# A change to a kernel

A Trainium2 kernel in raw Bass. Each change is traced through the code before it is run; then its result is given, and at the end why.

## The inputs

From the reference program:

~~~python
D_MODEL = 1024
BATCH = 1
SEQ = 256
DEPTH = 2
CHUNK = 64
N_A_LAYERS = DEPTH // 2
N_B_LAYERS = DEPTH - N_A_LAYERS
MIX_WIDTH = D_MODEL
MEM_TOKENS = 256
MEM_HEADS = 4
MEM_WIDTH = D_MODEL // 4
MEM_HEAD_DIM = MEM_WIDTH // MEM_HEADS
A_WIDTH = MIX_WIDTH - MEM_WIDTH
A_HEADS = 4
A_HEAD_DIM = A_WIDTH // A_HEADS
A_CONV = 4
B_HEAD_DIM = 64
B_HEADS = A_WIDTH // B_HEAD_DIM
B_WIDTH = B_HEADS * B_HEAD_DIM
BAND_CHUNKS = 9
BAND = BAND_CHUNKS * CHUNK
KV_PAD = BAND - CHUNK
MAX_REL = 128
REL_SIZE = MAX_REL + CHUNK
D_FF = ((8 * D_MODEL // 3 + 127) // 128) * 128
FFN_CONV = 3
A_IN = 4 * A_WIDTH + 2 * A_HEADS + MEM_WIDTH
B_IN = B_WIDTH + MEM_WIDTH
EPS = 1e-6
D_FF_2 = 2816
N_NORMS = 6
HEAD_DIM = 64
CONV_CH = 512
CONV_K = 31
SWA_HQ = 8
SWA_HKV = 2
SWA_G = SWA_HQ // SWA_HKV
WINDOW = 128
BLK = 128
FOX_H = 16
AB_IN = 2 * CONV_CH + SWA_HQ * HEAD_DIM + 2 * SWA_HKV * HEAD_DIM
AB_OUT = CONV_CH + SWA_HQ * HEAD_DIM
FOX_IN = 3 * FOX_H * HEAD_DIM + FOX_H
NEG = -1e30
def setup_inputs(seed=0):
    out = dict(first_inputs(seed))
    for name, value in second_inputs(seed + 1).items():
        if name != "x":
            out[name + "_2"] = value
    return out
def setup_inputs(seed=0):
    import zlib
    import numpy as np
    out = dict(_drawn_inputs(seed))
    spreads = {}
    factors = {'a_conv_b': 5.126, 'ffn_conv_b': 3.146, 'conv_ln_b_2': 3.628}
    for name, (base, spread) in spreads.items():
        noise = np.random.default_rng([zlib.crc32(name.encode()), seed]).standard_normal(out[name].shape)
        drawn = base * np.exp(spread * noise) if base else spread * noise
        out[name] = __import__('jax').numpy.asarray(drawn.astype(out[name].dtype))
    for name, factor in factors.items():
        out[name] = (out[name] * factor).astype(out[name].dtype)
    return out
~~~

## The kernel

This version passes the check below. Parts that the changes do not touch are left out, as marked.

~~~python
from contextlib import ExitStack
import concourse.bass as bass
from concourse import mybir
F32 = mybir.dt.float32
F32R = mybir.dt.float32r
BF16 = mybir.dt.bfloat16
ALU = mybir.AluOpType
ACT = mybir.ActivationFunctionType
AXX = mybir.AxisListType.X
P = 128
D = 1024
NCH = D // P
SEQ = 256
NTB = SEQ // P
HALF = 512
RING = 10
SLOTE = 1056
# ... lines 18 to 23 left out
A_WIDTH = 768
A_HEADS = 4
A_DH = A_WIDTH // A_HEADS
ACH = A_WIDTH // P
VA = A_DH + 1
DH = 64
B_HEADS = 12
REL = 192
CHUNK = 64
MEM_HEADS = 4
# ... lines 34 to 41 left out
CAUSAL = 3 * P
GATES = 2 * A_HEADS
# ... lines 44 to 53 stand in the diff
    GROUPS[("ffn", f)] = (FFN_AT[f], 4, 512)
def gate_slots(f, s):
    return FFN_AT[f] + 4 + 6 * (s - 1)
def down_slots(f, s):
# ... lines 58 to 74 stand in the diff
POST = 4
FINAL = EV[1]
FREED = {}
def count_releases():
    n = 0
    for name in ORDER:
# ... lines 81 to 85 left out
        if name[0] == "ffn":
            for s in range(1, STEPS):
                for part in range(2):
                    t = gate_slots(name[1], s) + 2 * part
# ... lines 90 to 100 stand in the diff
            [down_slots(name, s) + k for s in range(STEPS) for k in range(2)]
        for t in slots[:-1]:
# ... lines 103 to 112 left out
C_MIX, C_FFN, C_KV, C_FINAL, C_ACW, C_ACB, C_AHG = 0, 16, 32, 40, 48, 96, 108
C_NG2, C_LNG, C_LNB = 128, 224, 228
# ... lines 115 to 123 stand in the diff
    while left:
        n = min(left, P - at % P)
        out.append((at // P, at % P, n))
        at, left = at + n, left - n
    return out
# ... lines 129 to 139 stand in the diff
    return [(0, 256), (256, 512)] if kind.startswith("mem") else [(0, P), (P, CAUSAL)]
def build(nc, x, mem, norm_mix_g, norm_ffn_g, a_w_in, a_gate_b, a_conv_w, a_conv_b, a_head_g, a_w_out,
          kv_norm_g, w_kv, b_w_in, b_rel_bias, b_w_out, mem_w_kv, ffn_w_up, ffn_conv_w, ffn_conv_b,
# ... lines 143 to 146 left out
    with ctx:
# ... lines 148 to 152 left out
        with nc.sbuf_tensor("raw", [P, RING, SLOTE], F32) as raw:
# ... lines 154 to 156 left out
        act_parts = sb("act_parts", [P, 2, NCH, SEQ], F32R)
        with nc.sbuf_tensor("tk", [P, NTB, HALF], F32) as tk:
            pass
        hid_even = sb("hid_even", [P, 2, 2, SEQ], F32R)
        hid_odd = sb("hid_odd", [P, 2, 2, SEQ], F32R)
        rstd = sb("rstd", [P, SEQ])
        with nc.sbuf_tensor("post_g", [P, D], F32) as post_g:
            pass
        mem_out = sb("mem_out", [P, 2, MCH, SEQ], F32R)
        qk = sb("qk", [P, 16, SEQ])
# ... lines 167 to 173 left out
        ident = sb("ident", [P, P])
        mean_c = sb("mean_c", [P, P])
        turn8 = sb("turn8", [P, P])
# ... lines 177 to 196 left out
        rx = sb("rx", [P, NTB])
# ... lines 198 to 200 left out
        with nc.sbuf_tensor("rowf", [FOX_H, 2, CAUSAL], F32R) as rowf:
            pass
        misc = sb("misc", [P, 4 * CAUSAL])
        with nc.sbuf_tensor("aux", [P, B_HEADS * CAUSAL], F32) as aux:
# ... lines 205 to 214 left out
        relb = aux[:, :].rearrange("p (h k) -> p h k", h=B_HEADS)
# ... lines 216 to 226 left out
        qm = qk[:, 14:16, :]
        sqv = tk[:, :, :].rearrange("p b (c t) -> p (b c) t", c=2)
        rstd_c = qk[:, 5, :]
        def diag(j):
            if j < 16:
                return qk[:, 8 + j // 2, j % 2 * P:(j % 2 + 1) * P]
            if j < 30:
                at = (j - 16) // 7 * D + P + (j - 16) % 7 * P
# ... lines 235 to 245 left out
        def act_part(part, c, b):
            return act_parts[:, part, c, b * P:(b + 1) * P]
# ... lines 248 to 251 left out
        rstd2 = rstd[:, :].rearrange("p (a t) -> p a t", a=1).to_broadcast([P, 2, SEQ])
        def hid_whole(s, part):
            return (hid_odd if s % 2 else hid_even)[:, part, :, :]
        def hid_part(s, b, part):
            return hid_whole(s, part)[:, :, b * P:(b + 1) * P]
# ... lines 257 to 263 stand in the diff
            return 4 * NARROW if t in NARROW_SLOTS else 2 * HALF
        two = [ctx.enter_context(nc.psum_tensor(f"two{j}", [P, 1024], F32)) for j in range(4)]
        bank = [two[j // 2][:, j % 2 * 512:(j % 2 + 1) * 512] for j in range(8)]
        acc = [[bank[0], bank[1]], [bank[2], bank[3]]]
# ... lines 268 to 272 left out
        place, before = {}, {}
        for phase, ways in WAYS.items():
# ... lines 275 to 278 left out
        landed = [sem(f"landed{r}") for r in range(RING)]
        hi_done = sem("hi_done")
        lo_done = sem("lo_done")
        w_tm = sem("w_tm")
        w_dn = sem("w_dn")
        pj_full = [sem(f"pj_full{b}") for b in range(NTB)]
        pj_free = [sem(f"pj_free{b}") for b in range(NTB)]
        t_full = [sem(f"t_full{b}") for b in range(NTB)]
        t_free = [sem(f"t_free{b}") for b in range(NTB)]
        acc_full = sem("acc_full")
        xt_full = sem("xt_full")
        ah = sem("ah")
        al = sem("al")
# ... lines 292 to 294 left out
        std_x = sem("std_x")
        rx_done = sem("rx_done")
# ... lines 297 to 302 left out
        fp_full = sem("fp_full")
        fp_taken = sem("fp_taken")
        rstd_ps = sem("rstd_ps")
# ... lines 306 to 338 left out
        h_olo = sem("h_olo")
# ... lines 340 to 386 left out
        def cols(c0, c=0, n=1):
            return par[:, c0 + c:c0 + c + n]
        @block.sync
        def _(sp):
            def slot_free(t):
                if t < RING:
                    return
                kind, n = FREED[t - RING]
                sp.wait_ge({"tm": w_tm, "pj": pj_full[1], "gu": gu_full, "fp": fp_full, "dn": w_dn, "acc": acc_full}[kind], n)
            def by_rows(w):
                return w.rearrange("(k p) n -> p k n", p=P)
            def group(name, w, n0):
                a, ns, n = GROUPS[name]
                k, v = NCH // ns, by_rows(w)
                for i in range(ns):
                    slot_free(a + i)
                    sp.dma_start(raw[:, (a + i) % RING, 0:k * n].rearrange("p (k n) -> p k n", k=k),
                                 v[:, i * k:(i + 1) * k, n0:n0 + n]).then_inc(landed[(a + i) % RING], 16)
# ... lines 405 to 448 left out
            def load_relb():
                sp.wait_ge(acc_full, 4 * EV["a"] + 4)
                sp.wait_ge(tab_out, 16)
                sp.dma_start(relb[:, :, 0:P],
                             bass.AP(tensor=tab_dram.tensor, offset=P, ap=[[1, P], [512, B_HEADS], [1, P]])).then_inc(relb_in, 16)
# ... lines 454 to 463 stand in the diff
            for name, n0 in (("ABG", 512), ("ABU", 0), ("ABQ", 1024), ("ABK", 1536)):
                group(name, ab_w_in_2[0], n0)
            out_rows("swa", ab_w_out_2[0])
            def swap_keys():
                for b in range(NTB):
                    sp.wait_ge(t_free[b], TI["ABK"] + 1)
                sp.dma_start(kswap[0:64, :], qk[64:128, 4, :]).then_inc(kswap_in, 16)
                sp.dma_start(kswap[64:128, :], qk[0:64, 4, :]).then_inc(kswap_in, 16)
            swap_keys()
            ffn(3, ffn_w_gate_2[0, 1], 0, ffn_w_up_2[0, 1], 0, ffn_w_down_2[0, 1])
# ... lines 474 to 488 stand in the diff
                for half in range(2):
                    sp.wait_ge(x_upd, 4 * EV[5] + 2 * b + half + 1)
                    sp.dma_start(out[0, b * P:(b + 1) * P, half * HALF:(half + 1) * HALF],
                                 x_tok[:, b, half * HALF:(half + 1) * HALF]).then_inc(stored, 16)
            sp.wait_ge(stored, 16 * 4)
        @block.gpsimd
        def _(pool):
# ... lines 496 to 545 left out
            for h in range(A_HEADS):
                pool.wait_ge(ml_e, h + 1)
                ev = e_sb[:, h % 2, :].rearrange("p (a k) -> p a k", a=3)[:, 0:3:2, :]
                nc.gpsimd.affine_select(out=ev, in_=ev, compare_op=ALU.is_ge, fill=0.0, base=0,
# ... lines 550 to 563 stand in the diff
                    pool.wait_ge(h_max, PAIR0["swa"] + n - 1)
                for half in range(2):
                    slope = 2.0 ** (-8.0 * (2 * n + half + 1) / SWA_HQ)
                    nc.gpsimd.tensor_scalar(swab[:, n % 2, half * CAUSAL:(half + 1) * CAUSAL], dist[:, :],
                                            -slope * DH ** 0.5, None, ALU.mult).then_inc(swab_ready, 1)
# ... lines 569 to 587 left out
        def _(act):
            split = [0]
            def splits(upto):
                while split[0] <= min(upto, SLOTS - 1):
                    t = split[0]
                    act.wait_ge(landed[t % RING], LANDED[t])
                    n = slot_size(t)
                    nc.scalar.copy(w_hi[:, t % RING, 0:n], raw[:, t % RING, 0:n]).then_inc(hi_done, 1)
                    split[0] += 1
# ... lines 597 to 621 left out
            def normed_hi(key, b):
                idx, inst, ni, col = NORMS[key]
                for half in range(2):
                    act.wait_ge(xt_full, 4 * idx + 2 * b + half + 1)
                    for c in range(4 * half, 4 * half + 4):
                        nc.scalar.activation(act_part(0, c, b), acc[b][half][:, c % 4 * P:(c % 4 + 1) * P], ACT.Copy,
                                             scale=cols(col, c)).then_inc(ah, 1)
# ... lines 629 to 646 left out
            def rx_ready(key, b):
                act.wait_ge(rx_done, 2 * NORMS[key][2] + b + 1)
            def whole(name, b):
                act.wait_ge(pj_full[b], GI[name] + 1)
# ... lines 651 to 701 left out
            def to_tk(name, key, b, n=HALF, at=0):
                whole(name, b)
                rx_ready(key, b)
                return nc.scalar.activation(tk[:, b, 0:n], pj[b][:, at:at + n], ACT.Copy, scale=rx[:, b:b + 1])
            def to_values(b, at, lo, n):
                return nc.scalar.activation(vtok[:, b, at:at + n], pj[b][:, lo:lo + n], ACT.Copy, scale=rx[:, b:b + 1])
            def turned(name, dst, b, n):
                act.wait_ge(t_full[b], TI[name] + 1)
                nc.scalar.copy(dst, tb[b][:, 0:n * P].rearrange("p (k t) -> p k t", k=n)).then_inc(t_free[b], 1)
# ... lines 711 to 726 left out
            def pt_copy(phase, n):
                kind, _, _ = PAIRS[phase][n]
                g, w = PAIR0[phase] + n, width(kind)
                act.wait_ge(h_pt, g + 1)
                if g >= 2:
                    act.wait_ge(h_o, g - 1)
                nc.scalar.copy(pt_sb[:, g % 2, :].rearrange("p (a n) -> p a n", a=2)[:, :, 0:w],
                               place[g][:, :].rearrange("p (a n) -> p a n", a=2)[:, :, 0:w]).then_inc(h_ptc, 1)
            def o_hi(phase, n):
                g, (kind, _, c) = PAIR0[phase] + n, PAIRS[phase][n]
                act.wait_ge(h_o, g + 1)
                nc.scalar.copy(out_whole(kind, c, 0), place[g][:, 0:SEQ]).then_inc(h_ohi, 1)
# ... lines 739 to 816 left out
            exps("a_mem", 0)
# ... lines 818 to 824 left out
            exps("a_mem", 1)
# ... lines 826 to 873 left out
            for b in range(NTB):
                for c in range(ACH):
                    if c % 4 == 0:
                        act.wait_ge(ml_t, 2 * b + c // 4 + 1)
                    nc.scalar.activation(act_part(0, c, b), hm_turned(b, c), ACT.Copy, scale=cols(C_AHG, c)).then_inc(ml_yhi, 1)
            splits(45)
# ... lines 880 to 907 stand in the diff
            arrive(EV[1], 2, ACT.Silu)
            ffn(2, False)
# ... lines 910 to 975 left out
                exps("fox", 2 * m)
# ... lines 977 to 979 left out
                exps("fox", 2 * m + 1)
# ... lines 981 to 993 left out
        def _(dve):
            chain = [0]
            split = [0]
            def step(ins):
                chain[0] += 1
                ins.then_inc(dve_step, 1)
                dve.wait_ge(dve_step, chain[0])
            def splits(upto):
                while split[0] <= min(upto, SLOTS - 1):
                    t = split[0]
                    dve.wait_ge(hi_done, t + 1)
                    r, n = t % RING, slot_size(t)
                    nc.vector.tensor_tensor(w_lo[:, r, 0:n], raw[:, r, 0:n], w_hi[:, r, 0:n], ALU.subtract).then_inc(lo_done, 1)
                    split[0] += 1
# ... lines 1008 to 1010 left out
            def rx_ready(key, b):
                dve.wait_ge(rx_done, 2 * NORMS[key][2] + b + 1)
            def normed_lo(key, b):
                idx, inst, ni, col = NORMS[key]
                for half in range(2):
                    dve.wait_ge(ah, 16 * inst + 8 * b + 4 * half + 4)
                    for c in range(4 * half, 4 * half + 4):
                        nc.vector.scalar_tensor_tensor(out=act_part(1, c, b), in0=acc[b][half][:, c % 4 * P:(c % 4 + 1) * P],
                                                       scalar=cols(col, c), in1=act_part(0, c, b), op0=ALU.mult,
                                                       op1=ALU.subtract).then_inc(al, 1)
# ... lines 1021 to 1130 left out
            def turned(name, dst, b, at, n):
                dve.wait_ge(t_full[b], TI[name] + 1)
                return nc.vector.tensor_copy(dst[:, :, b * P:(b + 1) * P],
                                             tb[b][:, at * P:(at + n) * P].rearrange("p (k t) -> p k t", k=n))
# ... lines 1135 to 1181 left out
            def o_lo(phase, n):
                g, (kind, _, c) = PAIR0[phase] + n, PAIRS[phase][n]
                dve.wait_ge(h_ohi, g + 1)
                nc.vector.tensor_tensor(out_whole(kind, c, 1), place[g][:, 0:SEQ], out_whole(kind, c, 0), ALU.subtract).then_inc(h_olo, 1)
# ... lines 1186 to 1348 left out
            for b in range(NTB):
                for c in range(ACH):
                    if c % 4 == 0:
                        dve.wait_ge(ml_yhi, ACH * b + min(c + 4, ACH))
                    nc.vector.scalar_tensor_tensor(out=act_part(1, c, b), in0=hm_turned(b, c), scalar=cols(C_AHG, c),
                                                   in1=act_part(0, c, b), op0=ALU.mult, op1=ALU.subtract).then_inc(ml_ylo, 1)
            splits(45)
# ... lines 1356 to 1378 stand in the diff
            arrive(EV[1], 2)
            ffn(2, False)
            arrive(EV[2], "swa")
            def take_u(b):
                dve.wait_ge(pj_full[b], GI["ABU"] + 1)
# ... lines 1384 to 1387 left out
            def tap(c, j):
                src = apad[:, c, j:j + SEQ]
# ... lines 1390 to 1446 left out
            def f_sums():
                dve.wait_ge(gates_c, 2)
                nc.vector.tensor_scalar(c_sb[:, :, :], st[:, 64:64 + NTB * FOX_H].rearrange("p (b h) -> p b h", b=2), DH ** 0.5,
                                        None, ALU.mult).then_inc(gates_a, 1)
            def f_rows():
                dve.wait_ge(gates_t, 2)
                nc.vector.tensor_copy(pick[:, :], ident[0:FOX_H, 0:FOX_H])
                step(nc.vector.tensor_scalar(rowc[:, :], st[0:FOX_H, SEQ:2 * SEQ], -1.0, None, ALU.mult))
                nc.vector.tensor_copy(rowf[:, 0, 0:P], rowc[:, 0:P])
# ... lines 1456 to 1465 stand in the diff
            take_fvb(0)
            splits(430)
# ... lines 1468 to 1470 left out
            sigmoid_end(2, FOX_H, 0)
            splits(432)
# ... lines 1473 to 1481 stand in the diff
                    o_lo("fox", 2 * m - 2)
                splits(t + 6)
                scores("fox", 2 * m)
                if m:
# ... lines 1486 to 1499 stand in the diff
            arrive(EV["fox"], 5)
            ffn(5, False)
# ... lines 1502 to 1504 left out
        def _(pe):
            def mm(dst, a, w, start, stop):
                return nc.tensor.matmul(dst, a, w, start=start, stop=stop, skip_group_check=True)
            def slot_ready(t):
                pe.wait_ge(lo_done, t + 1)
            def whole_slot(t, k):
                n = slot_size(t) // k
                return [w[:, t % RING, 0:k * n].rearrange("p (k n) -> p k n", k=k) for w in (w_hi, w_lo)]
            def project(name, b):
# ... lines 1514 to 1517 left out
                for k in range(NCH):
# ... lines 1519 to 1521 left out
                    hi, lo = whole_slot(t, per)
# ... lines 1523 to 1549 left out
            def turn(name, b, n, src=None):
                pe.wait_ge(pj_free[b], GI[name] + 1)
                if TI[name]:
                    pe.wait_ge(t_free[b], TI[name])
                src = tk[:, b, :] if src is None else src
                for c in range(n):
                    ins = nc.tensor.transpose(tb[b][:, c * P:(c + 1) * P], src[:, c * P:(c + 1) * P], ident[:, :])
                ins.then_inc(t_full[b], 1)
            def turn_x(key, b):
                idx = NORMS[key][0]
                for half in range(2):
# ... lines 1561 to 1565 left out
                        pe.wait_ge(x_upd, 4 * (idx - 2) + 2 * b + half + 1)
                    for c in range(4):
# ... lines 1568 to 1579 stand in the diff
                def gate_or_up(s, part):
                    n, dst = later(f, s), gate_up(s, part)
                    if s >= 3:
                        pe.wait_ge(ff_hid if part else ff_raw, n - 2)
                    elif s == 2:
                        pe.wait_ge(t_free[part], TI[("ffn", f)] + 1)
                    else:
                        pe.wait_ge(pj_free[part], GI[("ffn", f)] + 1)
                    for i in range(2):
                        t = gate_slots(f, s) + 2 * part + i
                        slot_ready(t)
                        hi, lo = whole_slot(t, 4)
# ... lines 1592 to 1599 left out
                def down(s, b):
# ... lines 1601 to 1606 left out
                    for half in range(2):
                        for k in range(2):
                            t = down_slots(f, s) + k
                            slot_ready(t)
                            hi, lo = whole_slot(t, 2)
# ... lines 1612 to 1616 left out
                            if end:
                                ins.then_inc(acc_full, 1)
                            elif b and half:
                                ins.then_inc(w_dn, 1)
# ... lines 1621 to 1627 stand in the diff
                gate_or_up(1, 1)
                for s in range(1, LAST):
# ... lines 1630 to 1637 left out
            def out_chunk(phase, ready, i, b):
                first, order, _ = OUT[phase]
                c, t = order[i], first + i
# ... lines 1641 to 1647 stand in the diff
                    mm(acc[b][half], a_hi, hi[:, half, :], i == 0, False)
                    mm(acc[b][half], a_hi, lo[:, half, :], False, False)
                    ins = mm(acc[b][half], a_lo, hi[:, half, :], False, end)
                    if end:
                        ins.then_inc(acc_full, 1)
                if b and not end:
                    ins.then_inc(w_dn, 1)
            def project_out(phase, ready, between=None):
# ... lines 1656 to 1682 left out
            def scores(phase, n):
                kind, h0, _ = PAIRS[phase][n]
                g = PAIR0[phase] + n
                if before[g]:
                    pe.wait_ge(h_olo, before[g])
                for half in range(2):
                    h = h0 + half
                    q, k = head_qk(kind, h)
                    dst = place[g][:, half * 512:(half + 1) * 512]
                    if kind == "fox":
# ... lines 1693 to 1704 stand in the diff
                g = PAIR0[phase] + n
                pe.wait_ge(h_p, g + 1)
# ... lines 1707 to 1713 left out
            def values(phase, n):
# ... lines 1715 to 1717 left out
                for half in range(2):
                    dst = place[g][DH * half:DH * (half + 1), :]
                    pt = pt_sb[:, g % 2, half * 512:(half + 1) * 512]
                    nc.tensor.matmul(dst[:, 0:SEQ], head_v(kind, h0 + half, 0), pt[:, 0:SEQ], start=True, stop=False,
                                     skip_group_check=True)
# ... lines 1723 to 1726 left out
            def attention(phase, between=None):
# ... lines 1728 to 1742 left out
            def all_taken(name, last_turn):
                for b in range(NTB):
                    pe.wait_ge(pj_free[b], GI[name] + 1)
                    pe.wait_ge(t_free[b], TI[last_turn] + 1)
# ... lines 1747 to 1860 left out
            def a_ready(c, b):
                if c < ACH:
# ... lines 1863 to 1906 stand in the diff
                    ins = nc.tensor.matmul(bank[i][:, 0:SEQ], diag(j), apad[:, PE_CHUNKS[i], j:j + SEQ], start=j == 0,
                                           stop=j == CONV_K - 1, skip_group_check=True)
# ... lines 1909 to 1951 left out
            def swa_ready(c, b):
                if c < CCH:
                    pe.wait_ge(cv_lo, c + 1)
                else:
                    pe.wait_ge(h_olo, PAIR0["swa"] + c - CCH + 1)
# ... lines 1957 to 1959 left out
            def f_turn():
                pe.wait_ge(gates_a, 2)
# ... lines 1962 to 1991 stand in the diff
            project("FVA", 1)
            fox_part(0, 0, 0)
# ... lines 1994 to 2055 left out
~~~

## The check

Each version is built for the chip and then run in the instruction-level simulator with its race detector on. The run must end, and the outputs must be finite and agree with the reference within bounds. A version can fail by a data race, a semaphore race, a deadlock, NaN or inf, wrong values, a read of memory that it has not written, or a refusal by the build. The simulator fills memory that was never written with NaN and refuses most reads of bytes that still belong to an earlier tile.

## Change 1, to the kernel above

~~~diff
--- before.py
+++ after.py
@@ -44,10 +44,11 @@
 NARROW = 264
 GROUPS = {"M0": (0, 4, 512), "M1": (4, 4, 512), "GQ": (8, 2, NARROW), "VO0": (10, 4, 512), "VO1": (14, 4, 512),
           "QK0": (18, 4, 512), "QK1": (22, 4, 512), "QK2": (26, 4, 512), "VO2": (30, 4, 512),
-          "KV0": (108, 4, 512), "KV1": (112, 4, 512), "KV2": (116, 4, 512), "BIN0": (120, 4, 512), "BIN1": (124, 4, 512),
+          "VA": (108, 4, 512), "VB": (126, 2, 256),
           "ABG": (268, 4, 512), "ABU": (272, 4, 512), "ABQ": (276, 4, 512), "ABK": (280, 2, 256),
           "FV0": (422, 4, 512), "FVB": (426, 2, NARROW), "FVA": (428, 2, NARROW)}
 FOX_PAIRS = 430
+BAND_PARTS = {"QM": 112, "Q0": 114, "Q1": 116, "Q2": 118, "K0": 120, "K1": 122, "K2": 124}
 FFN_AT = [42, 136, 202, 290, 356, 454]
 SLOTS = 520
 for f in range(6):
@@ -58,17 +59,21 @@
     return gate_slots(f, s + 1) + 4 if s < LAST else FFN_AT[f] + 64
 def fox_slots(m, part):
     return FOX_PAIRS + 4 * m + 2 * part
-SPREAD = [0, 1, 2, 3, 4, "fox", 5]
+PARTS = {"VA": list(BAND_PARTS.items()),
+         "FVA": [(("fox", m, part), fox_slots(m, part)) for m in range(4) for part in range(2)]}
+PART_AT = dict(PARTS["VA"] + PARTS["FVA"])
+PI = {name: n for n, name in enumerate(PART_AT)}
+SPREAD = [0, "kv", 1, 2, 3, 4, "fox", 5]
 def later(f, s):
     return LAST * f + s
 NARROW_SLOTS = {a + i for a, ns, n in GROUPS.values() if n == NARROW for i in range(ns)}
 ORDER = ["M0", "M1", "GQ", "VO0", "VO1", "QK0", "QK1", "QK2", "VO2"] + [("ffn", 0)] + \
-        ["KV0", "KV1", "KV2", "BIN0", "BIN1"] + [("ffn", 1)] + [("ffn", 2)] + ["ABG", "ABU", "ABQ", "ABK"] + [("ffn", 3)] + [("ffn", 4)] + \
+        ["VA", "VB"] + [("ffn", 1)] + [("ffn", 2)] + ["ABG", "ABU", "ABQ", "ABK"] + [("ffn", 3)] + [("ffn", 4)] + \
         ["FV0", "FVB", "FVA"] + [("ffn", 5)]
 GI = {name: n for n, name in enumerate(ORDER)}
 TI = {name: n for n, name in enumerate(g for g in ORDER if g not in
-                                       ("VO0", "VO1", "VO2", "KV2", "ABG", "FVB", "FVA", "FV0"))}
-OUT = {"a": (34, [6, 7, 0, 1, 2, 3, 4, 5], 2), "band": (128, [0, 1, 2, 3, 4, 5, 6, 7], 4),
+                                       ("VO0", "VO1", "VO2", "VA", "VB", "ABG", "FVB", "FVA", "FV0"))}
+OUT = {"a": (34, [6, 7, 0, 1, 2, 3, 4, 5], 2), "band": (128, [6, 7, 0, 1, 2, 3, 4, 5], 4),
        "swa": (282, [4, 5, 6, 7, 0, 1, 2, 3], 4), "fox": (446, [0, 1, 2, 3, 4, 5, 6, 7], 4)}
 EVENTS = ["a", 0, "band", 1, 2, "swa", 3, 4, "fox", 5]
 EV = {name: n for n, name in enumerate(EVENTS)}
@@ -90,11 +95,10 @@
                     n += 1
                     FREED[t] = ("tm", n)
                     FREED[t + 1] = ("gu", 2 * later(name[1], s) - 1 + part)
-        if name == "FVA":
-            for i in range(8):
-                n += 1
-                FREED[FOX_PAIRS + 2 * i] = ("tm", n)
-                FREED[FOX_PAIRS + 2 * i + 1] = ("fp", i + 1)
+        for part, t in PARTS.get(name, []):
+            n += 1
+            FREED[t] = ("tm", n)
+            FREED[t + 1] = ("fp", PI[part] + 1)
     n = 0
     for e, name in enumerate(EVENTS):
         slots = [OUT[name][0] + i for i in range(NCH)] if name in OUT else \
@@ -115,9 +119,9 @@
 C_FCW = [256, 384]
 C_FCB = [256 + 66, 384 + 66]
 C_CW, C_CB = 512, 636
-NORMS = {"a": (1, 1, 0, C_MIX), 0: (2, 2, 1, C_FFN), "kv": (3, 3, 2, C_KV), "band": (3, 4, 2, C_MIX + 8),
-         1: (4, 5, 3, C_FFN + 8), 2: (5, 6, 5, C_NG2), "swa": (6, 7, 6, C_NG2 + 16), 3: (7, 8, 7, C_NG2 + 32),
-         4: (8, 9, 8, C_NG2 + 48), "fox": (9, 10, 9, C_NG2 + 64), 5: (10, 11, 10, C_NG2 + 80)}
+NORMS = {"a": (1, 1, 0, C_MIX), 0: (2, 2, 1, C_FFN), "kv": (3, 3, 2, C_KV), "band": (3, 4, 2, C_MIX + 8), "kv2": (3, 5, 2, C_KV),
+         1: (4, 6, 3, C_FFN + 8), 2: (5, 7, 5, C_NG2), "swa": (6, 8, 6, C_NG2 + 16), 3: (7, 9, 7, C_NG2 + 32),
+         4: (8, 10, 8, C_NG2 + 48), "fox": (9, 11, 9, C_NG2 + 64), 5: (10, 12, 10, C_NG2 + 80)}
 N_FINAL = 4
 def a_head_rows(h):
     at, left, out = h * A_DH, A_DH, []
@@ -129,11 +133,11 @@
 def pairs(kind, heads, chunk):
     return [(kind, 2 * j, chunk + j) for j in range(heads // 2)]
 PAIRS = {"a_mem": pairs("mem0", MEM_HEADS, 6),
-         "band": pairs("band", B_HEADS, 0) + pairs("mem1", MEM_HEADS, 6),
+         "band": pairs("mem1", MEM_HEADS, 6) + pairs("band", B_HEADS, 0),
          "swa": pairs("swa", SWA_HQ, 4),
          "fox": pairs("fox", FOX_H, 0)}
 PAIR0 = {"a_mem": 0, "band": 2, "swa": 10, "fox": 14}
-WAYS = {"a_mem": (0, 0), "band": (0, 1, 2, 3) * 2, "swa": (1, 2, 3, 1), "fox": (0, 1, 3, 0, 1, 3, 2, 3)}
+WAYS = {"a_mem": (0, 0), "band": (3, 3, 0, 1, 3, 1, 2, 3), "swa": (1, 2, 3, 1), "fox": (0, 1, 3, 0, 1, 3, 2, 3)}
 def width(kind):
     return 512 if kind.startswith("mem") else CAUSAL
 def cuts(kind):
@@ -257,7 +261,9 @@
         def out_whole(kind, c, part):
             if kind == "fox" and c < 4:
                 return fox_parts[:, part, c, :]
-            if kind == "mem0":
+            if kind == "band" and c < 2:
+                return hid_odd[:, part, c, :]
+            if kind.startswith("mem"):
                 return mem_out[:, part, c - ACH, :]
             return act_parts[:, part, c, :]
         def slot_size(t):
@@ -454,10 +460,19 @@
                 sp.dma_start(relb[:, :, P:CAUSAL],
                              bass.AP(tensor=tab_dram.tensor, offset=0, ap=[[1, P], [512, B_HEADS], [1, 2 * P]])).then_inc(relb_in, 16)
             ffn(0, ffn_w_up[0], DFF, ffn_w_up[0], 0, ffn_w_down[0], {4: load_relb})
+            def part_rows(name, w, n0):
+                for i in range(2):
+                    t = PART_AT[name] + i
+                    slot_free(t)
+                    sp.dma_start(raw[:, t % RING, 0:2 * HALF].rearrange("p (k n) -> p k n", k=4),
+                                 by_rows(w)[:, 4 * i:4 * i + 4, n0:n0 + SEQ]).then_inc(landed[t % RING], 16)
+            group("VA", w_kv, A_WIDTH)
+            part_rows("QM", b_w_in[0], A_WIDTH)
             for j in range(3):
-                group(f"KV{j}", w_kv, j * HALF)
-            for j in range(2):
-                group(f"BIN{j}", b_w_in[0], j * HALF)
+                part_rows(f"Q{j}", b_w_in[0], j * SEQ)
+            for j in range(3):
+                part_rows(f"K{j}", w_kv, j * SEQ)
+            group("VB", w_kv, A_WIDTH + HALF)
             out_rows("band", b_w_out[0])
             ffn(1, ffn_w_up[1], DFF, ffn_w_up[1], 0, ffn_w_down[1])
             ffn(2, ffn_w_gate_2[0, 0], 0, ffn_w_up_2[0, 0], 0, ffn_w_down_2[0, 0])
@@ -474,15 +489,9 @@
             ffn(4, ffn_w_gate_2[1, 0], 0, ffn_w_up_2[1, 0], 0, ffn_w_down_2[1, 0])
             for name, n0 in (("FV0", 2048), ("FVB", 2824), ("FVA", 2560)):
                 group(name, fox_w_in_2[0], n0)
-            fv = by_rows(fox_w_in_2[0])
             for m in range(4):
                 for part in range(2):
-                    for i in range(2):
-                        t = fox_slots(m, part) + i
-                        n0 = part * D + m * SEQ
-                        slot_free(t)
-                        sp.dma_start(raw[:, t % RING, 0:2 * HALF].rearrange("p (k n) -> p k n", k=4),
-                                     fv[:, 4 * i:4 * i + 4, n0:n0 + SEQ]).then_inc(landed[t % RING], 16)
+                    part_rows(("fox", m, part), fox_w_in_2[0], part * D + m * SEQ)
             out_rows("fox", fox_w_out_2[0])
             ffn(5, ffn_w_gate_2[1, 1], 0, ffn_w_up_2[1, 1], 0, ffn_w_down_2[1, 1])
             for b in range(NTB):
@@ -550,14 +559,13 @@
                                         pattern=[[0, 2], [1, P]], channel_multiplier=-1).then_inc(ml_mask, 1)
             def gain_row(vec):
                 pool.dma_start(post_g[:, :], spread(vec, D)).then_inc(gain_in, 16)
-            pool.wait_ge(acc_full, 4 * EV["a"] + 4)
-            gain_row(final_g)
             pool.wait_ge(relb_in, 32)
             for half in (0, 2):
                 v = relb[CHUNK:P, :, half * P + CHUNK:(half + 1) * P]
                 ins = nc.gpsimd.memset(v, NEG)
             ins.then_inc(vec_const, 1)
             pool.wait_ge(acc_full, 4 * EV["band"] + 4)
+            gain_row(final_g)
             nc.gpsimd.memset(apad[:, :, 0:CONV_K - 1], 0.0).then_inc(vec_const, 1)
             def alibi(n):
                 if n >= 2:
@@ -880,28 +888,73 @@
             arrive(EV["a"], 0, ACT.Silu)
             ffn(0, True)
             arrive(EV[0], "kv", None)
-            def take_kv(j, b):
-                name = f"KV{j}"
-                if j == 0:
-                    ins = to_tk(name, "kv", b)
-                elif j == 1:
-                    to_tk(name, "kv", b, SEQ)
-                    ins = to_values(b, 0, SEQ, SEQ)
-                else:
-                    whole(name, b)
-                    ins = to_values(b, SEQ, 0, HALF)
-                ins.then_inc(pj_free[b], 1)
-            for j in range(3):
-                for b in range(NTB):
-                    take_kv(j, b)
-                    if j == 2:
-                        normed_hi("band", b)
-                    splits(GROUPS[f"KV{j}"][0] + 9 + 2 * b)
-            for j in range(2):
-                for b in range(NTB):
-                    to_tk(f"BIN{j}", "band", b).then_inc(pj_free[b], 1)
-                    splits(GROUPS[f"BIN{j}"][0] + 9 + 2 * b)
-            attention("band", lambda n: splits(137) if n == 1 else None)
+            def take_v(name, b, at, n):
+                whole(name, b)
+                to_values(b, at, 0, n).then_inc(pj_free[b], 1)
+            def hi_chunk(key, c, b):
+                nc.scalar.activation(act_part(0, c, b), acc[b][c // 4][:, c % 4 * P:(c % 4 + 1) * P], ACT.Copy,
+                                     scale=cols(NORMS[key][3], c)).then_inc(ah, 1)
+            def band_hi(b):
+                if b == 0:
+                    whole("VA", 0)
+                for c in range(NCH):
+                    if b and c % 2 == 0:
+                        act.wait_ge(w_tm, FREED[108 + c // 2][1]) if c < 6 else whole("VA", 1)
+                    hi_chunk("band", c, b)
+            def keys_hi(half):
+                act.wait_ge(fp_full, PI["Q2"] + 1) if half else act.wait_ge(w_tm, FREED[PART_AT["Q2"]][1])
+                for c in range(4 * half, 4 * half + 4):
+                    for b in range(NTB):
+                        hi_chunk("kv2", c, b)
+            take_v("VA", 0, 0, HALF)
+            band_hi(0)
+            splits(115)
+            band_hi(1)
+            take_v("VA", 1, 0, HALF)
+            splits(117)
+            exps("band", 0)
+            splits(119)
+            pt_copy("band", 0)
+            o_hi("band", 0)
+            splits(120)
+            keys_hi(0)
+            splits(121)
+            keys_hi(1)
+            splits(122)
+            exps("band", 1)
+            splits(123)
+            pt_copy("band", 1)
+            splits(124)
+            exps("band", 2)
+            o_hi("band", 1)
+            splits(125)
+            exps("band", 3)
+            splits(126)
+            pt_copy("band", 2)
+            exps("band", 4)
+            splits(127)
+            pt_copy("band", 3)
+            o_hi("band", 2)
+            splits(128)
+            take_v("VB", 0, HALF, SEQ)
+            pt_copy("band", 4)
+            o_hi("band", 3)
+            splits(129)
+            take_v("VB", 1, HALF, SEQ)
+            exps("band", 5)
+            o_hi("band", 4)
+            splits(130)
+            exps("band", 6)
+            pt_copy("band", 5)
+            splits(131)
+            o_hi("band", 5)
+            pt_copy("band", 6)
+            exps("band", 7)
+            splits(133)
+            o_hi("band", 6)
+            pt_copy("band", 7)
+            splits(135)
+            o_hi("band", 7)
             splits(141)
             arrive(EV["band"], 1, ACT.Silu)
             ffn(1, True)
@@ -1356,23 +1409,78 @@
             arrive(EV["a"], 0)
             ffn(0, True)
             arrive(EV[0], "kv")
-            for j in range(2):
-                splits(115 + 4 * j)
-                for b in range(NTB):
-                    splits(GROUPS[f"KV{j}"][0] + 9 + 2 * b)
-                    turned(f"KV{j}", qk[:, 6:10, :] if j == 0 else qk[:, 10:12, :], b, 0, 4 - 2 * j).then_inc(t_free[b], 1)
-            normed_lo("band", 0)
+            def lo_chunk(key, c, b):
+                nc.vector.scalar_tensor_tensor(out=act_part(1, c, b), in0=acc[b][c // 4][:, c % 4 * P:(c % 4 + 1) * P],
+                                               scalar=cols(NORMS[key][3], c), in1=act_part(0, c, b), op0=ALU.mult,
+                                               op1=ALU.subtract).then_inc(al, 1)
+            def band_lo(b):
+                for c in range(NCH):
+                    dve.wait_ge(ah, 16 * NORMS["band"][1] + 8 * b + c + 1)
+                    lo_chunk("band", c, b)
+            def keys_lo(half):
+                for c in range(4 * half, 4 * half + 4):
+                    for b in range(NTB):
+                        dve.wait_ge(ah, 16 * NORMS["kv2"][1] + 2 * c + b + 1)
+                        lo_chunk("kv2", c, b)
+            def take_part(name, src, dst):
+                dve.wait_ge(fp_full, PI[name] + 1)
+                nc.vector.tensor_tensor(dst, src.rearrange("p (k t) -> p k t", k=2), rstd2, ALU.mult).then_inc(fp_taken, 1)
+            band_lo(0)
+            splits(115)
+            band_lo(1)
+            dve.wait_ge(rstd_ps, SPREAD.index("kv") + 1)
+            step(nc.vector.tensor_copy(rstd[:, :], bank[6][:, 0:SEQ]))
+            splits(116)
+            take_part("QM", bank[7], qm)
+            splits(117)
+            scores("band", 0)
+            splits(118)
+            take_part("Q0", bank[4], qk[:, 0:2, :])
+            probs("band", 0)
+            splits(119)
+            take_part("Q1", bank[5], qk[:, 2:4, :])
+            o_lo("band", 0)
+            splits(120)
+            keys_lo(0)
+            scores("band", 1)
+            splits(121)
+            keys_lo(1)
+            take_part("Q2", bank[4], qk[:, 4:6, :])
+            splits(122)
+            probs("band", 1)
+            splits(123)
+            take_part("K0", bank[5], qk[:, 6:8, :])
+            splits(124)
+            scores("band", 2)
+            o_lo("band", 1)
             splits(125)
-            normed_lo("band", 1)
+            take_part("K1", bank[4], qk[:, 8:10, :])
+            scores("band", 3)
+            probs("band", 2)
+            splits(126)
+            scores("band", 4)
+            probs("band", 3)
+            splits(127)
+            take_part("K2", bank[5], qk[:, 10:12, :])
+            o_lo("band", 2)
+            probs("band", 4)
+            splits(128)
+            o_lo("band", 3)
             splits(129)
-            for b in range(NTB):
-                turned("BIN0", qk[:, 0:4, :], b, 0, 4).then_inc(t_free[b], 1)
-                splits(131 + 2 * b)
-            for b in range(NTB):
-                turned("BIN1", qk[:, 4:6, :], b, 0, 2)
-                turned("BIN1", qm, b, 2, 2).then_inc(t_free[b], 1)
+            scores("band", 5)
+            o_lo("band", 4)
+            splits(130)
+            scores("band", 6)
+            probs("band", 5)
+            splits(131)
+            probs("band", 6)
+            o_lo("band", 5)
+            scores("band", 7)
+            splits(133)
+            probs("band", 7)
+            o_lo("band", 6)
             splits(135)
-            attention("band", lambda n: splits(137) if n == 1 else None)
+            o_lo("band", 7)
             splits(141)
             arrive(EV["band"], 1)
             ffn(1, True)
@@ -1456,10 +1564,8 @@
                 step(nc.vector.tensor_copy(rowf[:, 0, P:CAUSAL], rowc[:, :]))
                 nc.vector.tensor_tensor(rowf[:, 1, 0:P], rowc[:, 0:P], rowf[:, 0, 0:P], ALU.subtract)
                 nc.vector.tensor_tensor(rowf[:, 1, P:CAUSAL], rowc[:, :], rowf[:, 0, P:CAUSAL], ALU.subtract).then_inc(gates_m, 1)
-            def take_part(m, part):
-                dve.wait_ge(fp_full, 2 * m + part + 1)
-                nc.vector.tensor_tensor(qk[:, 8 * part + 2 * m:8 * part + 2 * m + 2, :],
-                                        bank[4 + part].rearrange("p (k t) -> p k t", k=2), rstd2, ALU.mult).then_inc(fp_taken, 1)
+            def take_pair(m, part):
+                take_part(("fox", m, part), bank[4 + part], qk[:, 8 * part + 2 * m:8 * part + 2 * m + 2, :])
             dve.wait_ge(rstd_ps, SPREAD.index("fox") + 1)
             step(nc.vector.tensor_copy(rstd[:, :], acc[0][0][:, 0:SEQ]))
             splits(429)
@@ -1473,9 +1579,9 @@
             f_sums()
             splits(433)
             f_rows()
-            take_part(0, 0)
+            take_pair(0, 0)
             splits(435)
-            take_part(0, 1)
+            take_pair(0, 1)
             for m in range(4):
                 t = fox_slots(m, 0)
                 if m:
@@ -1486,14 +1592,14 @@
                     o_lo("fox", 2 * m - 1)
                 splits(t + 7)
                 if m < 3:
-                    take_part(m + 1, 0)
+                    take_pair(m + 1, 0)
                 scores("fox", 2 * m + 1)
                 splits(t + 8)
                 probs("fox", 2 * m)
                 probs("fox", 2 * m + 1)
                 splits(t + 9)
                 if m < 3:
-                    take_part(m + 1, 1)
+                    take_pair(m + 1, 1)
             o_lo("fox", 6)
             o_lo("fox", 7)
             splits(459)
@@ -1568,12 +1674,27 @@
                         ins = nc.tensor.transpose(acc[b][half][:, c * P:(c + 1) * P],
                                                   x_tok[:, b, (4 * half + c) * P:(4 * half + c + 1) * P], ident[:, :])
                     ins.then_inc(xt_full, 1)
-            def spread_rstd(key):
+            def spread_rstd(key, dst):
                 for b in range(NTB):
                     pe.wait_ge(rx_done, 2 * NORMS[key][2] + b + 1)
-                    ins = nc.tensor.matmul(acc[0][0][:, b * P:(b + 1) * P], rx[:, b:b + 1].to_broadcast([P, P]), ident[:, :],
+                    ins = nc.tensor.matmul(dst[:, b * P:(b + 1) * P], rx[:, b:b + 1].to_broadcast([P, P]), ident[:, :],
                                            start=True, stop=True, skip_group_check=True)
                 ins.then_inc(rstd_ps, 1)
+            def part(name, dst, i, normed=None):
+                t = PART_AT[name] + i
+                slot_ready(t)
+                hi, lo = whole_slot(t, 4)
+                for k in range(4):
+                    c = 4 * i + k
+                    if normed:
+                        pe.wait_ge(ah, normed(c))
+                        pe.wait_ge(al, normed(c))
+                    for j in range(2):
+                        d, w = dst[:, j * SEQ:(j + 1) * SEQ], slice(j * P, (j + 1) * P)
+                        mm(d, hi[:, k, w], act_parts[:, 0, c, :], c == 0 and j == 0, False)
+                        mm(d, hi[:, k, w], act_parts[:, 1, c, :], False, False)
+                        ins = mm(d, lo[:, k, w], act_parts[:, 0, c, :], False, c == NCH - 1)
+                ins.then_inc(fp_full if i else w_tm, 1)
             def ffn(f, conv):
                 def turn_hid(b):
                     turn(("ffn", f), b, 4 if conv else 2, gu_t[b] if conv else hid_t[b])
@@ -1621,7 +1742,7 @@
                 turn_x(f, 0)
                 first_project(("ffn", f), 0, f, lambda: turn_x(f, 1))
                 first_project(("ffn", f), 1, f)
-                spread_rstd(f)
+                spread_rstd(f, acc[0][0])
                 turn_hid(0)
                 gate_or_up(1, 0)
                 turn_hid(1)
@@ -1641,7 +1762,7 @@
                 slot_ready(t)
                 ready(c, b)
                 hi, lo = whole_slot(t, 2)
-                kind = "mem0" if phase == "a" and c >= ACH else phase
+                kind = "mem" if phase in ("a", "band") and c >= ACH else phase
                 a_hi, a_lo = (out_whole(kind, c, part)[:, b * P:(b + 1) * P] for part in range(2))
                 end = i == NCH - 1
                 for half in range(2):
@@ -1693,12 +1814,11 @@
                         for part in range(2):
                             nc.tensor.matmul(dst[:, 0:CAUSAL], pick[:, h:h + 1].to_broadcast([FOX_H, P]), rowf[:, part, :],
                                              start=part == 0, stop=False, skip_group_check=True)
+                    if kind == "band":
+                        nc.tensor.matmul(dst[:, 0:CAUSAL], turn8[:, :], relb[:, h, :], start=True, stop=False, skip_group_check=True)
                     for b, (lo, hi) in enumerate(cuts(kind)):
-                        ins = nc.tensor.matmul(dst[:, lo:hi], q[:, b * P:(b + 1) * P], k[:, 0:hi - lo], start=kind != "fox",
-                                               stop=kind != "band", skip_group_check=True)
-                        if kind == "band":
-                            ins = nc.tensor.matmul(dst[:, lo:hi], turn8[:, :], relb[:, h, lo:hi], start=False, stop=True,
-                                                   skip_group_check=True)
+                        ins = nc.tensor.matmul(dst[:, lo:hi], q[:, b * P:(b + 1) * P], k[:, 0:hi - lo],
+                                               start=kind not in ("fox", "band"), stop=True, skip_group_check=True)
                 ins.then_inc(h_s, 1)
             def turns(phase, n):
                 kind, _, _ = PAIRS[phase][n]
@@ -1863,44 +1983,89 @@
                     pe.wait_ge(ml_ylo, ACH * b + c + 1)
             project_out("a", a_ready, {2: turn_heads})
             ffn(0, True)
+            def band_normed(c):
+                return 16 * NORMS["band"][1] + NCH + c + 1
+            def keys_normed(c):
+                return 16 * NORMS["kv2"][1] + 2 * c + 2
+            def band_part(name, dst, i):
+                if i == 0 and name in ("Q2", "K0", "K1", "K2"):
+                    pe.wait_ge(fp_taken, PI[name] - 1)
+                part(name, dst, i, {"QM": band_normed, "K0": keys_normed}.get(name))
+            def band_out(i, b):
+                if i == 0:
+                    pe.wait_ge(h_olo, PAIR0["band"] + (6 if b else 3))
+                out_chunk("band", lambda c, b: pe.wait_ge(h_olo, PAIR0["band"] + (c - 6 if c >= 6 else c + 2) + 1), i, b)
             turn_x("kv", 0)
-            first_project("KV0", 0, "kv", lambda: turn_x("kv", 1))
-            first_project("KV0", 1, "kv")
-            turn("KV0", 0, 4)
-            project("KV1", 0)
-            turn("KV0", 1, 4)
-            project("KV1", 1)
-            turn("KV1", 0, 2)
-            project("KV2", 0)
-            turn("KV1", 1, 2)
-            project("KV2", 1)
-            first_project("BIN0", 0, "band")
-            first_project("BIN0", 1, "band")
-            turn("BIN0", 0, 4)
-            project("BIN1", 0)
-            turn("BIN0", 1, 4)
-            project("BIN1", 1)
-            turn("BIN1", 0, 4)
-            turn("BIN1", 1, 4)
-            all_taken("BIN1", "BIN1")
+            first_project("VA", 0, "kv", lambda: turn_x("kv", 1))
+            first_project("VA", 1, "kv")
+            spread_rstd("kv", bank[6])
+            band_part("QM", bank[7], 0)
+            band_part("QM", bank[7], 1)
+            pe.wait_ge(pj_free[0], GI["VA"] + 1)
+            band_part("Q0", bank[4], 0)
+            pe.wait_ge(fp_taken, PI["QM"] + 1)
+            scores("band", 0)
+            band_part("Q0", bank[4], 1)
+            pe.wait_ge(pj_free[1], GI["VA"] + 1)
+            band_part("Q1", bank[5], 0)
+            turns("band", 0)
+            band_part("Q1", bank[5], 1)
+            values("band", 0)
+            band_part("Q2", bank[4], 0)
+            scores("band", 1)
+            band_part("Q2", bank[4], 1)
+            band_part("K0", bank[5], 0)
+            band_part("K0", bank[5], 1)
+            turns("band", 1)
+            band_part("K1", bank[4], 0)
+            values("band", 1)
             pe.wait_ge(vec_const, 1)
-            def last_of_pairs(phase, n):
-                return lambda: [stage(phase, n + k) for k, stage in ((1, turns), (0, values)) if n + k < len(PAIRS[phase])]
-            def attention_start(phase):
-                last = len(PAIRS[phase])
-                for n in range(last):
-                    scores(phase, n)
-                    if n >= 1:
-                        turns(phase, n - 1)
-                    if n >= 2:
-                        values(phase, n - 2)
+            pe.wait_ge(fp_taken, PI["K0"] + 1)
+            scores("band", 2)
+            band_part("K1", bank[4], 1)
+            scores("band", 3)
+            band_part("K2", bank[5], 0)
+            turns("band", 2)
+            pe.wait_ge(fp_taken, PI["K1"] + 1)
+            scores("band", 4)
+            band_part("K2", bank[5], 1)
+            turns("band", 3)
+            values("band", 2)
+            project("VB", 0)
+            turns("band", 4)
+            values("band", 3)
+            pe.wait_ge(fp_taken, PI["K2"] + 1)
+            project("VB", 1)
+            scores("band", 5)
+            values("band", 4)
+            band_out(0, 0)
+            band_out(1, 0)
+            for b in range(NTB):
+                pe.wait_ge(pj_free[b], GI["VB"] + 1)
+            scores("band", 6)
+            band_out(2, 0)
+            band_out(3, 0)
+            turns("band", 5)
+            band_out(4, 0)
+            values("band", 5)
+            scores("band", 7)
+            turns("band", 6)
+            band_out(0, 1)
+            band_out(1, 1)
+            band_out(2, 1)
+            values("band", 6)
+            turns("band", 7)
+            band_out(3, 1)
+            band_out(5, 0)
+            values("band", 7)
+            band_out(6, 0)
+            band_out(7, 0)
+            for i in range(4, NCH):
+                band_out(i, 1)
+            ffn(1, True)
+            ffn(2, False)
             def pair_ready(phase, first):
                 return lambda c, b: pe.wait_ge(h_olo, PAIR0[phase] + c - first + 1)
-            attention_start("band")
-            pe.wait_ge(h_olo, PAIR0["band"] + 6)
-            project_out("band", pair_ready("band", 0), {1: last_of_pairs("band", 6), 3: last_of_pairs("band", 7)})
-            ffn(1, True)
-            ffn(2, False)
             def conv_taps(i, lo, hi):
                 for j in range(lo, hi):
                     pe.wait_ge(diags, CONV_K * i + j + 1)
@@ -1962,30 +2127,22 @@
                 for b in range(NTB):
                     ins = nc.tensor.transpose(st[0:FOX_H, SEQ + b * P:SEQ + (b + 1) * P], c_sb[:, b, :], ident[:, :])
                 ins.then_inc(gates_t, 1)
-            def fox_part(m, part, i):
-                dst, t = bank[4 + part], fox_slots(m, part) + i
+            def fox_part(m, which, i):
+                name = ("fox", m, which)
                 if i == 0 and m:
-                    pe.wait_ge(fp_taken, 2 * m + part - 1)
+                    pe.wait_ge(fp_taken, PI[name] - 1)
                 if i == 0 and m == 0:
-                    pe.wait_ge(pj_free[part], GI["FVA"] + 1)
-                slot_ready(t)
-                hi, lo = whole_slot(t, 4)
-                for k in range(4):
-                    for j in range(2):
-                        c, d, w = 4 * i + k, dst[:, j * SEQ:(j + 1) * SEQ], slice(j * P, (j + 1) * P)
-                        mm(d, hi[:, k, w], act_parts[:, 0, c, :], c == 0 and j == 0, False)
-                        mm(d, hi[:, k, w], act_parts[:, 1, c, :], False, False)
-                        ins = mm(d, lo[:, k, w], act_parts[:, 0, c, :], False, c == NCH - 1)
-                ins.then_inc(fp_full if i else w_tm, 1)
+                    pe.wait_ge(pj_free[which], GI["FVA"] + 1)
+                part(name, bank[4 + which], i)
             def fox_scores(n):
-                pe.wait_ge(fp_taken, 2 * (n // 2) + 2)
+                pe.wait_ge(fp_taken, PI[("fox", n // 2, 1)] + 1)
                 scores("fox", n)
             def fox_out(i, b):
                 out_chunk("fox", pair_ready("fox", 0), i, b)
             turn_x("fox", 0)
             first_project("FV0", 0, "fox", lambda: turn_x("fox", 1))
             first_project("FV0", 1, "fox")
-            spread_rstd("fox")
+            spread_rstd("fox", acc[0][0])
             project("FVB", 0)
             project("FVB", 1)
             project("FVA", 0)
~~~

### Trace

1. Hunks in order.
   - Tables: groups KV*/BIN* become VA (108–111) and VB (126–127). Parts are QM 112, Q0 114, Q1 116, Q2 118, K0 120, K1 122, K2 124. SPREAD gains "kv".
   - OUT["band"] order becomes 6, 7, 0..5, still from slot 128.
   - FREED gives each part one `w_tm` and one `fp_full`.
   - NORMS adds "kv2" as instance 5 and shifts the later ones.
   - PAIRS["band"] puts the mem1 pairs first. WAYS is (3,3,0,1,3,1,2,3).
   - `out_whole`: band c<2 goes to `hid_odd`, mem1 to `mem_out`.
   - sp: loads go in the new slot order.
   - pool: `gain_row(final_g)` moves behind the band's `acc_full`.
   - act and dve: hand-interleaved streams of splits, normalisation and attention.
   - fox `take_part` and `fox_part` become shared helpers.
   - pe: `spread_rstd(key, dst)`, `part`, bias matmul first in `scores`, and a hand-interleaved band section.

2. Are the weight columns and slots right? VA takes w_kv 768..1279 to `vtok` 0..511; VB takes 1280..1535 to 512..767. Q takes b_w_in 0..767, QM 768..1023, K takes w_kv 0..767. DMA order follows slot numbers 108..135. The release counts follow PE order: VA, QM, Q0, Q1, Q2, K0, K1, K2, VB. Consistent.

3. Does `post_g` overlap `mem_out`? `post_g` is a closed `with` just before `mem_out`, and both take 4096 bytes per partition. The final gain must therefore not land while mem1 outputs live. `pool.wait_ge(acc_full, 4 * EV["band"] + 4)` is 12, after every output matmul of the band, and `gain_row` now follows it. Closed by that line.

4. Is `act_parts` rewritten before its readers finish? `band_hi(0)` waits for VA's b=0. `band_hi(1)` waits `FREED[108 + c // 2]` per two chunks, then `whole("VA", 1)`. `keys_hi(0)` waits the `w_tm` of slot 118 (Q2, c 0..3), `keys_hi(1)` waits fp_full ≥ 4. DVE waits `ah` per chunk. PE reads QM at ah, al ≥ 64+8+c+1, and K0 at ≥ 80+2c+2. o_hi of pair 4 (c=2) is the first output into `act_parts`, and ACT runs it after `take_v("VB", 1, ...)`, whose wait shows the last projection done. Pairs 2 and 3 use `hid_odd`. Ordered.

5. PSUM reuse. Q2 in bank 4 waits fp_taken ≥ 2 (Q0 taken), K0 in bank 5 waits 3, K1 waits 4, K2 waits 5. Pair 0 in banks 6–7 waits QM taken, and DVE copied `rstd` out of bank 6 before that. Pairs 2 and 3 take banks 0–3 only after K0 has waited for all of kv2. `band_out` at b=0 waits h_olo ≥ 5 (two0 finished), at b=1 it waits 8 (two1 finished). Pair 6 in two2 waits both VB `pj_free`. The `scores` change starts columns 0:384 with the bias, then adds both cuts; start clears the bits once per bank, so the sum holds.

6. Do ACT and DVE read one bank together? The old `normed_lo` waited for four chunks, a whole bank. `band_lo` now waits only `c + 1`, so DVE can read chunk c of `acc[b][half]` while ACT reads c+1. The Trainium skill's PSUM page says two engines on one bank and quadrant collide, reads against reads included. That is a hazard on the chip. Whether the detector reports a pair of reads is not shown, so it remains possible rather than certain.

7. Do the three in-order streams make progress? First, DVE enters `band_lo(0)` before `splits(115)`, so slots 108..111 must already be split. The fox section similarly waits on `rstd_ps`, after FV0's 422..425, before its own `splits(429)`, so the unseen ffn splits appear to reach the next first group. The ffn lines themselves are left out.

8. Early trips. ACT `splits(117)` lets DVE take QM; pair 0's scores feed exps 0, then `splits(119)`; DVE probs 0 lets PE do turns 0, Q1 (116, 117) and values 0. `keys_hi(0)` follows Q2's slot 118, and slot 119 is already split. K0 uses 120, 121, both split before DVE takes K0. This part moves.

9. Middle. PE K1 part 0 needs slot 122: ACT splits it before exps 1. K1 part 1 needs 123, K2 needs 124 and 125; ACT has split 125 after o_hi 1, before exps 3. VB needs 126, 127: ACT splits 127 after exps 4, and DVE before taking K2. PE scores 5 then waits pair 3's o_lo; ACT reaches o_hi 3 after pt_copy 4, whose turns 4 PE has issued. Moves.

10. Last part: which slot does each `band_out` need, and who has split it? `out_chunk` has `t = first + i` with first 128, then `slot_ready(t)`, that is lo_done ≥ t+1.
   - `band_out(0, 0)`: 128; `band_out(1, 0)`: 129. ACT ran `splits(128)` and `splits(129)` before the stages concerned.
   - `band_out(2, 0)`: 130. ACT's `splits(130)` follows o_hi 4, and PE issued values 4 already. Met.
   - `band_out(3, 0)`: slot 131, lo_done ≥ 132.

11. Follow slot 131. DVE's `splits(131)` waits `hi_done` ≥ 132 for it. ACT gives that increment in its own `splits(131)`. Its order there is
   `splits(130)`, `exps("band", 6)`, `pt_copy("band", 5)`, `splits(131)`.
   `pt_copy("band", 5)` has g = 2+5 = 7 and does `act.wait_ge(h_pt, g + 1)`, so 8, the mark for pair 5 turned. PE issues `scores("band", 6)`, `band_out(2, 0)`, `band_out(3, 0)`, and only then `turns("band", 5)`.

12. Could something break this circle? The counter `split[0]` stands at 131 on ACT after `splits(130)`, whose bound is inclusive, so 131 itself is not split. No earlier ACT call names a higher bound: the sequence is 115, 117, 119, 120 .. 130. Slot 131's landing is not the obstacle; slot 121 is freed by K0. The increment of `h_pt` in `turns` is in left-out lines, but with one count per pair the value 8 needs pair 5's turn. The circle is PE at lo_done 132, DVE at hi_done 132, ACT at h_pt 8, PE. No data or timing alters it.

13. Remaining places. The fox helpers index `PI` from 7 upward and `fp_taken` continues from 7, so `PI[name] - 1` and `PI[...] + 1` match the old counts shifted by 7. The b=1 chunks come in order of i after their b=0 ones, so `w_dn` would be right.

14. Weighing: the circle in steps 10–12 holds on every schedule. The shared-bank reads of step 6 come earlier but only count if the detector treats two reads as a conflict. The forecast is a hang at the band's output projection, with PE waiting for slot 131.

Verdict before the run: it deadlocks (chance of passing: 4 in 100).

### Result

The version failed with a data race.

~~~text
RaceCondition: Single-core race (core 0)
READ(rx) without proper synchronization with prior op WRITE(rx) which is DVE instruction #394, but this READ is only synchronized with DVE instructions through #393.
Prior Instruction I-4448 : DVE Reciprocal wait:S[std_x]>=5 out=[dt.float32@rx_set:[[2, 128], [1, 1]]] in=[dt.float32@ssx_set:[[2, 128], [1, 1]]]  update:S[rx_done]++1
Current Instruction I-1911 : ACT Activation wait:S[pj_full0]>=11 out=[dt.float32@vals_set:[[2048, 128], [1, 512]]] in=[dt.float32@two2_set:[[1024, 128], [1, 512]], 0, dt.float32@rx_set:[[2, 128], [1, 1]], 0] func=ActivationFunctionType.Copy  update:S[pj_free0]++1
~~~

## Trying a fix

The prior op is DVE's Reciprocal writing a column of `rx`, with `update:S[rx_done]++1`. The current op is ACT's Copy out of two2, scaled by `rx`; it waits only `pj_full0` ≥ 11, which is `GI["VA"] + 1`. DVE #393 and #394 are instruction counts. The old `take_kv` passed through `to_tk` and its `rx_ready`; `take_v` has only `whole`. The projection never reads `rx`. `take_v` must wait rx_done ≥ 5 + b, which covers VA and VB. Steps 10-12's circle also holds. Moreover, `band_out(4, 0)` needs slot 132 while ACT's `splits(133)` stands behind `o_hi("band", 5)`, whose `values` follows it on PE. Both engines must split through 132 earlier. Step 6's shared-bank reads need whole-bank `ah` waits.

~~~diff
--- before.py
+++ after.py
@@ -891,4 +891,5 @@
             def take_v(name, b, at, n):
                 whole(name, b)
+                rx_ready("kv", b)
                 to_values(b, at, 0, n).then_inc(pj_free[b], 1)
             def hi_chunk(key, c, b):
@@ -944,8 +945,7 @@
             exps("band", 5)
             o_hi("band", 4)
-            splits(130)
+            splits(132)
             exps("band", 6)
             pt_copy("band", 5)
-            splits(131)
             o_hi("band", 5)
             pt_copy("band", 6)
@@ -1416,10 +1416,10 @@
             def band_lo(b):
                 for c in range(NCH):
-                    dve.wait_ge(ah, 16 * NORMS["band"][1] + 8 * b + c + 1)
+                    dve.wait_ge(ah, 16 * NORMS["band"][1] + 8 * b + 4 * (c // 4) + 4)
                     lo_chunk("band", c, b)
             def keys_lo(half):
                 for c in range(4 * half, 4 * half + 4):
                     for b in range(NTB):
-                        dve.wait_ge(ah, 16 * NORMS["kv2"][1] + 2 * c + b + 1)
+                        dve.wait_ge(ah, 16 * NORMS["kv2"][1] + 8 * half + 8)
                         lo_chunk("kv2", c, b)
             def take_part(name, src, dst):
@@ -1473,5 +1473,5 @@
             scores("band", 6)
             probs("band", 5)
-            splits(131)
+            splits(132)
             probs("band", 6)
             o_lo("band", 5)
~~~

`rx_ready("kv", b)` orders both token blocks behind their Reciprocals, which wait for nothing in the band. Slots 131 and 132 reuse the places of 121 and 122, which PE frees in K0 and K1, so ACT can split them after `o_hi("band", 4)`; DVE follows before `o_lo("band", 5)`. The wider `ah` waits end within one ACT half. The risk is another hidden race or count in the left-out lines around PSUM or tile reuse; a pass is somewhat more likely than not. Chance of passing: 66 in 100.

The patched version failed with a data race.

~~~text
PsumBankConflict: PSUM bank conflict (core 0): Activation READ(two1) and the earlier DVE READ(two1) both use PSUM bank 2, partitions 0-31, and nothing orders them: the earlier instruction is DVE instruction #398 and engine Activation is only synchronized with DVE instructions through #396. Two engines may not access one 2048-byte PSUM bank within the same 32-partition quadrant at the same time, reads included and whether or not their bytes overlap (here partitions 0-127 on DVE and 0-127 on Activation): the bank is one single-ported RAM per partition and the hardware does not arbitrate. On trn2 the NEFF runs to completion and NRT reports TRAINIUM_NC_ERROR_TYPE_PSUM_COLLISION (NRT_EXEC_COMPLETED_WITH_ERR, code 1004), a colliding read can return corrupted data and a colliding Activation or DVE write is mostly dropped; measured for every pairing of a PE write, an Activation read or write and a DVE read or write in one block, clean across quadrants and across banks. Order the two with a semaphore wait, or put them on different banks. (neuron-cc's scheduler fences such pairs, in a pass con
~~~

### A second try, on top of the first

The first patch held for the `rx` race, which no longer shows; another fault it hid now does. ACT is the current reader of bank 2 in two1, which is `acc[1][0]`; DVE #398 is the earlier one. `band_hi(1)` starts once `w_tm` marks slot 108. That marks only chunks 0 and 1 of kv as multiplied, so through PE it shows only their `al` counts. The kv lo copies of chunks 2 and 3 are likely #397 and #398, past the ordered #396. The fourth and eighth kv copies may still read a bank that ACT rereads for the band norm. At c=4, slot 110 has the same gap in bank 3. The repair is an `al` wait in `band_hi`: 60 before c=0 and 64 before c=4. The cut message tail is not needed.

~~~diff
--- before.py
+++ after.py
@@ -900,4 +900,6 @@
                     whole("VA", 0)
                 for c in range(NCH):
+                    if b and c % 4 == 0:
+                        act.wait_ge(al, 16 * NORMS["kv"][1] + 8 * b + c + 4)
                     if b and c % 2 == 0:
                         act.wait_ge(w_tm, FREED[108 + c // 2][1]) if c < 6 else whole("VA", 1)
~~~

The kv counts of `al` for b=1 end at 48+8+8, so 60 and 64 name each whole bank finished by DVE. Those copies depend only on earlier kv `ah` counts, so the wait closes no circle. b=0 is already covered by `whole("VA", 0)`, and `keys_hi` follows QM, which waits for every band `al`. The remaining risk is a further bank or slot conflict later in the band, after this stop, or in the left-out lines. Chance of passing: 70 in 100.

The patched version passed the check.

The pass confirms the patched version as a whole; it was not run on a chip. No run tested the slot-order and `ah` hunks alone. The patch cures both races and gives up DVE reading one chunk of a bank while ACT reads the next. That #397 and #398 are chunks 2 and 3 is a guess at left-out lines. That the Reciprocals and the kv lo copies wait for nothing in the band also rests on left-out lines.

## Why change 1 failed

The deciding rule is that an access which follows another engine's write of the same bytes needs proper synchronization with that write, as the first message puts it; the Trainium skill's architecture page calls the engines independent processors synchronised only by semaphores. Before the change, `rx_ready` inside `to_tk` protected the scale on the same ACT queue. With the change, a chip could read an older `rx` and scale the values wrongly; whether timing would hide it is not run.

The runs showed a second fault with a rule of its own: two engines may not access one PSUM bank in the same quadrant at once, two reads included, as the second message and the skill's PSUM page state. A count that PE gives shows what PE has consumed. It shows nothing of DVE's later reads of the same bank. Before the change `normed_hi("band", b)` came after the whole projections of KV0, KV1 and KV2, which need every kv lo copy of that block.

The trace in hindsight. No step looked inside `take_v`. Step 4 cites `take_v("VB", 1, ...)` only for its `pj_full` wait, and did not ask about its scale.

The removed `take_kv` called `to_tk` for j = 0 and 1, and the bare `to_values` calls came after it on the same ACT queue. Listing the waits that left with `take_kv` would have shown the loss.

Step 4's "Ordered" holds for `act_parts`, which is all it asked about. Step 6 asked about shared PSUM banks but looked only at DVE following ACT. In `band_hi(1)` the order is reversed: ACT rereads a bank that DVE may not have finished for "kv". Step 6 left open whether the detector reports a pair of reads; the second run shows that it does. The patched version makes `band_lo` and `keys_lo` wait for whole banks.

The circle of steps 10 to 12 agrees with the printed order, but no run showed it: the first failing run stopped on a race, and the second already had the slots moved. The patched version has ACT split slots 131 and 132 before `pt_copy("band", 5)`, and so has neither that circle nor the one at slot 132.

To carry over. When a rewrite replaces a block with smaller helpers, list each wait inside the helpers it used to call, here `rx_ready` in `to_tk`, and find who now makes it before the first read on that engine. Where a whole-block wait becomes a per-chunk one, check each PSUM bank for another engine's reads or writes that the finer count does not cover.
